# Two-layer hybrid of top-k attention, state-space scan and convolutional feed-forward

A Trainium2 kernel in Tile, and a series of changes to it. Each change is traced through the code, then its result is given.

Each of two layers runs indexed top-64 attention and a two-chunk state-space scan side by side, merges them through gates, and ends in a convolutional feed-forward block. Weights arrive in 128-row chunks on the sync queue into five `raw` slots, are split by ScalarE and VectorE into float32r high and low parts, and feed three matmuls per block into the `acc` PSUM tiles. `take` walks `order`, keeps up to three plain chunks, the one taken among them, split in `whi` and `wlo`, and places chunks listed in `early` into activation buffers that are between uses. Generators in the lanes norm, attn and scan are stepped from `take` and drained by `finish`, so most of their small matmuls and elementwise work fall between weight chunks. The framework derives waits from tile accesses and gives out slots tag by tag.

## The inputs

The reference program's inputs, by name, type and shape:

~~~text
x: float32 [1, 256, 1024]
norm_mix_w: float32 [2, 1024]
w_in: float32 [2, 1024, 9320]
ssd_conv_w: float32 [2, 4, 3072]
ssd_conv_b: float32 [2, 3072]
ssd_dt_bias: float32 [2, 32]
ssd_a_log: float32 [2, 32]
ssd_d: float32 [2, 32]
ssd_norm_w: float32 [2, 2048]
w_proj_attn: float32 [2, 1024, 1024]
w_proj_ssd: float32 [2, 2048, 1024]
w_out: float32 [2, 1024, 1024]
norm_ffn_w: float32 [2, 1024]
ffn_w_up: float32 [2, 1024, 5632]
ffn_conv_w: float32 [2, 3, 5632]
ffn_conv_b: float32 [2, 5632]
ffn_w_down: float32 [2, 2816, 1024]
norm_final_w: float32 [1024]
~~~

## The kernel

This version passes the check below.

~~~python
from contextlib import ExitStack
import numpy as np
import concourse.bass as bass
import concourse.tile as tile
from concourse import mybir
from concourse._compat import with_exitstack
F32 = mybir.dt.float32
F32R = mybir.dt.float32r
I32 = mybir.dt.int32
AF = mybir.ActivationFunctionType
OP = mybir.AluOpType
AX = mybir.AxisListType
PSUM = bass.MemoryType.PSUM
DRAM = bass.MemoryType.DRAM
P = 128
L = 2
T = 256
D = 1024
KD = D // P
NH = 8
NF = 22
XT = 24
EPS = 1e-6
SCALE = 128 ** -0.5
FILL = -3.0e38
TAKEN = -3.4e38
BIG = 1.0e30
TOPK = 64
RAW_BUFS = 5
SPLIT_BUFS = 3
_SMALL = {}
_n = 0
for _name, _w in (("nmw", L * KD), ("nfw", L * KD), ("nlw", KD), ("cw", L * 4 * XT), ("cb", L * XT),
                  ("dsk", L * 16), ("snw", L * 16), ("fw", L * 3 * 2 * NF), ("fb", L * 2 * NF),
                  ("dtb", L * 32), ("alog", L * 32)):
    _SMALL[_name] = (_n, _w)
    _n += _w
SMALL_W = _n
EARLY = {2: (12, "z0", "z1"), 3: (9, "z2", "z3"), 0: (6, "s0", "s1"), 1: (5, "s2", "s3"),
         4: (4, "x0", "x1"), 5: (3, "x2", "x3"), 6: (5, "ths", "ths"), 7: (12, "Xt", "pT")}
EARLY_MIX = {2: (20, "big0", "big0"), 3: (18, "big1", "big1"), 4: (16, "hxh", "hxh"), 5: (14, "hxl", "hxl"),
             6: (12, "ths", "ths"), 7: (10, "Xt", "pT")}
EARLY_FIRST = {}
EARLY_CONV = {}
ROPE_W = 16 * 2 + 16 * 2 + 8 * 2 + 8 * 2
@with_exitstack
def hybrid_kernel(ctx: ExitStack, tc: tile.TileContext, a: dict, out: bass.AP):
    nc = tc.nc
    const = ctx.enter_context(tc.tile_pool(name="const", bufs=1))
    wraw = ctx.enter_context(tc.tile_pool(name="wraw", bufs=RAW_BUFS))
    wsp = ctx.enter_context(tc.tile_pool(name="wsp", bufs=SPLIT_BUFS))
    act = ctx.enter_context(tc.tile_pool(name="act", bufs=1))
    tmp = ctx.enter_context(tc.tile_pool(name="tmp", bufs=2))
    psum = ctx.enter_context(tc.tile_pool(name="psum", bufs=2, space=PSUM))
    dram = ctx.enter_context(tc.tile_pool(name="dram", bufs=1, space=DRAM))
    def pst(tag, shape, bufs):
        t = psum.tile([P, 512], F32, name=tag, tag=tag, bufs=bufs)
        n = int(np.prod(shape[1:]))
        v = t[:shape[0], :n]
        if len(shape) == 3:
            v = v.rearrange("p (a b) -> p a b", a=shape[1])
        return v
    chunks, order, early = [], [], {}
    def add(src, b=8, c=128):
        order.append(len(chunks))
        chunks.append((src, b, c))
    def make_early(base, tiles):
        for e, (back, t0, t1) in tiles.items():
            early[base + e] = (t0, t1)
            if base > e:
                order.remove(base + e)
                order.insert(order.index(base - back) + 1, base + e)
    bases = []
    for l in range(L):
        bases.append(len(chunks))
        for c in range(2):
            for j in range(4):
                add(a["wi"][l, c, j], 2, 308)
        for c in range(3):
            for j in range(4):
                add(a["wq"][l, c, j], 2, 512)
        for i in range(8):
            add(a["wx"][l, i])
        for n in range(8):
            add(a["wx"][l, 8 + 2 * n])
            add(a["wx"][l, 9 + 2 * n])
            add(a["wgs"][l, n])
        for n in range(8):
            add(a["wga"][l, n])
            add(a["wpa"][l, n])
        for i in range(16):
            add(a["wz"][l, i])
        for j in range(8):
            add(a["wp1"][l, j])
        for n in range(4):
            add(a["wp2"][l, n, :, 0:8])
            add(a["wp2"][l, n, :, 8:16])
        for j in range(4):
            add(a["wo1"][l, j])
        for j in range(4):
            add(a["wo2"][l, j])
        for j in range(4):
            add(a["wu1"][l, j])
        for j in range(40):
            add(a["wu2"][l, j])
        for j in range(11):
            add(a["wd1"][l, j])
        for n in range(4):
            add(a["wd2"][l, n, :, 0:8])
            add(a["wd2"][l, n, :, 8:16])
            add(a["wd2"][l, n, :, 16:22], 6)
        make_early(len(chunks) - 12 - 11 - 44, EARLY)
    for base in bases:
        make_early(base, EARLY_MIX if base else {**EARLY_MIX, **EARLY_FIRST})
        make_early(base + 20, EARLY_CONV)
    st = {"cur": 0, "prep": 0, "dma": 0, "now": 0, "mm": None}
    lanes = {"norm": [], "attn": [], "scan": []}
    def side(lane, gen, delay):
        lanes[lane].append([st["now"] + delay, gen])
    def side_step(lane):
        q = lanes[lane]
        with tc.issue_after(st["mm"].ins):
            d = next(q[0][1], None)
        if d is None:
            q.pop(0)
        else:
            q[0][0] = st["now"] + d
    def side_steps():
        st["now"] += 1
        for lane, q in lanes.items():
            if q and q[0][0] <= st["now"]:
                side_step(lane)
    def finish(lane):
        while lanes[lane]:
            side_step(lane)
    raws, splits = {}, {}
    def load_some():
        while st["dma"] < len(order) and st["dma"] < st["prep"] + RAW_BUFS:
            i = order[st["dma"]]
            src, b, c = chunks[i]
            r = wraw.tile([P, 8 * 128], F32, name="raw", tag="raw")
            nc.sync.dma_start(r[:, :b * c].rearrange("p (b c) -> p b c", b=b), src)
            raws[i] = r[:, :b * c]
            st["dma"] += 1
    def split_tiles(j):
        if j in early:
            t0, t1 = early[j]
            if t0 == t1:
                t = act.tile([P, 2, 8 * 128], F32R, name=f"e{t0}", tag=t0)
                return [t[:, 0], t[:, 1]]
            return [(tmp if t in ("Xt", "pT") else act).tile([P, 8 * 128], F32R, name=f"e{t}", tag=t, bufs=1)
                    for t in (t0, t1)]
        return [wsp.tile([P, 8 * 128], F32R, name=t, tag=t) for t in ("whi", "wlo")]
    def take():
        i = st["cur"]
        with tc.high_priority():
            load_some()
            while st["prep"] < len(order):
                j = order[st["prep"]]
                if j not in early and sum(k not in early for k in splits) == SPLIT_BUFS:
                    break
                src, b, c = chunks[j]
                hi, lo = (t[:, :b * c] for t in split_tiles(j))
                r = raws.pop(j)
                nc.scalar.copy(out=hi, in_=r)
                nc.vector.tensor_sub(lo, r, hi.bitcast(F32))
                splits[j] = [t.rearrange("p (b c) -> p b c", b=b) for t in (hi, lo)]
                st["prep"] += 1
                load_some()
        st["cur"] += 1
        if st["mm"] is not None:
            side_steps()
        return splits.pop(i)
    ones = const.tile([P, P], F32, name="ones")
    nc.vector.memset(ones, 1.0)
    warm = const.tile([P, 1], F32, name="warm")
    nc.scalar.activation(warm, ones[:, 0:1], AF.Exp)
    small = const.tile([P, SMALL_W], F32, name="small")
    nc.scalar.dma_start(small[:, :L * KD], a["small"][:, :L * KD])
    xT = act.tile([P, KD, T], F32, name="xT")
    for k in range(0, KD, 2):
        nc.scalar.dma_start(xT[:, k:k + 2, :], a["x"][:, k:k + 2, :])
    nc.gpsimd.dma_start(small[:, L * KD:], a["small"][:, L * KD:])
    ident = const.tile([P, P], F32, name="ident")
    nc.gpsimd.dma_start(ident, a["ident"])
    tri = const.tile([P, P], F32, name="tri")
    nc.gpsimd.dma_start(tri, a["tri"])
    rope = const.tile([P, 2, ROPE_W], F32, name="rope")
    nc.gpsimd.dma_start(rope, a["rope"])
    cmask = const.tile([P, P], F32, name="cmask")
    nc.gpsimd.dma_start(cmask, a["cmask"])
    neg = const.tile([P, P], F32, name="neg")
    nc.vector.tensor_scalar(neg, cmask, -FILL, FILL, op0=OP.mult, op1=OP.add)
    def sm(name, l=None, n=None):
        o, w = _SMALL[name]
        v = small[:, o:o + w]
        if l is not None:
            v = v[:, l * (w // L):(l + 1) * (w // L)]
        return v
    half = const.tile([P, L * 5 * XT], F32, name="half")
    o0 = _SMALL["cw"][0]
    nc.vector.tensor_scalar(half, small[:, o0:o0 + L * 5 * XT], 0.5, None, op0=OP.mult)
    def cw(l, j, i):
        o = l * 4 * XT + j * XT + i
        return half[:, o:o + 1]
    def cb(l, i):
        o = L * 4 * XT + l * XT + i
        return half[:, o:o + 1]
    def fw(l, j, i):
        o = _SMALL["fw"][0] + l * 3 * 2 * NF + j * 2 * NF + i
        return small[:, o:o + 1]
    def fb(l, i):
        o = _SMALL["fb"][0] + l * 2 * NF + i
        return small[:, o:o + 1]
    def col(name, l, i):
        return sm(name, l)[:, i:i + 1]
    def rsqrt_col(src, n, scale, eps):
        m = tmp.tile([P, 8], F32, name="nm", tag="nm", bufs=2)[:, :n]
        y = tmp.tile([P, 8], F32, name="ny", tag="ny", bufs=3)[:, :n]
        t = tmp.tile([P, 8], F32, name="nt", tag="nt", bufs=2)[:, :n]
        nc.vector.tensor_scalar(m, src, scale, eps, op0=OP.mult, op1=OP.add)
        nc.vector.tensor_scalar(y.bitcast(I32), m.bitcast(I32), -0.5, float(0x5f3759df), op0=OP.mult, op1=OP.add)
        for _ in range(3):
            nc.vector.tensor_mul(t, y, y)
            nc.vector.scalar_tensor_tensor(t, t, -0.5, m, op0=OP.mult, op1=OP.mult)
            nc.vector.scalar_tensor_tensor(y, t, 1.5, y, op0=OP.add, op1=OP.mult)
        return y
    def diagonal(cols):
        dg = tmp.tile([P, 2, P], F32, name="dg", tag="dg", bufs=1)
        for c in range(2):
            nc.vector.tensor_scalar(dg[:, c, :], ident, cols[:, c:c + 1], None, op0=OP.mult)
        return dg
    def row_of(dg, ptag, pbufs, tag):
        ps = pst(ptag, [P, T], pbufs)
        nc.tensor.matmul(ps, ones, dg.rearrange("p a b -> p (a b)"), start=True, stop=True)
        r = tmp.tile([P, T], F32, name=tag, tag=tag, bufs=1)
        nc.scalar.copy(out=r, in_=ps)
        return r
    class Normed:
        def __init__(self, nw, split=True):
            self.nw = nw
            self.acc = tmp.tile([P, T], F32, name="ssq", tag="ssq", bufs=3)
            if split:
                self.h = [act.tile([P, 4, T], F32R, name=f"uh{i}", tag=t) for i, t in enumerate(("Bm", "Cm"))]
                self.l = [act.tile([P, 4, T], F32R, name=f"ul{i}", tag=t) for i, t in enumerate(("lg0", "lg1"))]
            self.split = split
        def hi(self, k):
            return self.h[k // 4][:, k % 4, :]
        def lo(self, k):
            return self.l[k // 4][:, k % 4, :]
        def ready(self, k):
            x = xT[:, k, :]
            if self.split:
                w = self.nw[:, k:k + 1]
                nc.scalar.activation(self.hi(k), x, AF.Copy, scale=w)
                nc.vector.scalar_tensor_tensor(self.lo(k), x, w, self.hi(k).bitcast(F32),
                                               op0=OP.mult, op1=OP.subtract)
            if k == 0:
                nc.scalar.activation(self.acc, x, AF.Square)
            else:
                sq = tmp.tile([P, T], F32, name="sq", tag="sq", bufs=2)
                nc.scalar.activation(sq, x, AF.Square)
                nc.gpsimd.tensor_add(self.acc, self.acc, sq)
        def scaled(self):
            h = act.tile([P, KD, T], F32R, name="hxh", tag="hxh")
            l = act.tile([P, KD, T], F32R, name="hxl", tag="hxl")
            for k in range(KD):
                t = tmp.tile([P, T], F32, name="ht", tag="ct", bufs=3)
                nc.vector.scalar_tensor_tensor(t, xT[:, k, :], self.nw[:, k:k + 1], self.row, op0=OP.mult, op1=OP.mult)
                nc.scalar.copy(out=h[:, k, :], in_=t)
                nc.vector.tensor_sub(l[:, k, :], t, h[:, k, :].bitcast(F32))
            return (lambda k: h[:, k, :]), (lambda k: l[:, k, :])
        def factor(self):
            ps = pst("sb", [P, 2], 2)
            for c in range(2):
                nc.tensor.matmul(ps[:, c:c + 1], self.acc[:, c * P:(c + 1) * P], ones[:, 0:1], start=True, stop=True)
            with tc.high_priority():
                self.cols = rsqrt_col(ps, 2, 1.0 / D, EPS)
                dg = diagonal(self.cols)
            yield 1
            self.row = row_of(dg, "sb", 2, "rrow")
    def acc_tile():
        return pst("acc", [P, T], 4)
    def feed(ps, w, hi, lo, ks, first, last):
        for j, k in enumerate(ks):
            f, e = first and j == 0, last and j == len(ks) - 1
            nc.tensor.matmul(ps, w[0][:, j, :], hi(k), start=f, stop=False)
            nc.tensor.matmul(ps, w[0][:, j, :], lo(k), start=False, stop=False)
            st["mm"] = nc.tensor.matmul(ps, w[1][:, j, :], hi(k), start=False, stop=e)
    def k_outer(n_pairs, hi, lo):
        pss = [acc_tile() for _ in range(4)]
        for j in range(n_pairs):
            wh, wl = take()
            wh = wh.rearrange("p (k n) c -> p k n c", k=2)
            wl = wl.rearrange("p (k n) c -> p k n c", k=2)
            for kk in range(2):
                for n in range(4):
                    feed(pss[n], (wh[:, kk, n:n + 1, :], wl[:, kk, n:n + 1, :]), hi, lo, [2 * j + kk],
                         j == 0 and kk == 0, j == n_pairs - 1 and kk == 1)
        return pss
    def n_outer(parts):
        ps = acc_tile()
        for i, (hi, lo, ks) in enumerate(parts):
            feed(ps, take(), hi, lo, ks, i == 0, i == len(parts) - 1)
        return ps
    nrm = Normed(sm("nmw", 0))
    for k in range(KD):
        nrm.ready(k)
    side("norm", nrm.factor(), 2)
    for l in range(L):
        tok = [act.tile([P, 8 * T], F32, name=f"big{t}", tag=f"big{t}")[:, :1856] for t in range(2)]
        V = [act.tile([P, T], F32, name=f"V{t}", tag=f"V{t}") for t in range(2)]
        wd = act.tile([P, 2, 40], F32, name="wd", tag="wd")
        def rotate(v, t, heads, dim, rot, o):
            h = rot // 2
            x = v.rearrange("p (h d) -> p h d", h=heads)
            cc = rope[:, t, o:o + rot][:, None, :].to_broadcast([P, heads, rot])
            sn = rope[:, t, o + rot:o + rot + h][:, None, :].to_broadcast([P, heads, h])
            sp = rope[:, t, o + rot + h:o + 2 * rot][:, None, :].to_broadcast([P, heads, h])
            r = tmp.tile([P, 160 * 2], F32, name="rot", tag="rot", bufs=2)[:, :heads * rot]
            r = r.rearrange("p (h d) -> p h d", h=heads)
            nc.vector.tensor_mul(r[:, :, 0:h], x[:, :, h:rot], sn)
            nc.vector.tensor_mul(r[:, :, h:rot], x[:, :, 0:h], sp)
            nc.vector.tensor_mul(x[:, :, 0:rot], x[:, :, 0:rot], cc)
            nc.vector.tensor_add(x[:, :, 0:rot], x[:, :, 0:rot], r)
        qiT = act.tile([P, 4, T], F32, name="qiT", tag="s0")
        kk4 = act.tile([P, 4, T], F32, name="kk4", tag="s1")
        kiT, kT = kk4[:, 0, :], kk4[:, 1:3, :]
        qT = [act.tile([P, 4, T], F32, name=f"qT{g}", tag=f"s{2 + g}") for g in range(2)]
        bias = [act.tile([P, (b + 1) * P], F32, name=f"bias{b}", tag=f"bias{b}") for b in range(2)]
        def index_stage():
            for t in range(2):
                s = slice(t * P, (t + 1) * P)
                rotate(tok[t][:, 0:576], t, 9, 64, 16, 64)
                kd = tmp.tile([P, 2, 64], F32, name="kd", tag="kd", bufs=1)
                nc.vector.tensor_copy(kd, tok[t][:, 512:576][:, None, :].to_broadcast([P, 2, 64]))
                yield 1
                ps = pst("sa", [P, 4, P], 2)
                for i in range(4):
                    nc.tensor.transpose(ps[:, i, :], tok[t][:, i * P:(i + 1) * P], ident)
                nc.scalar.copy(out=qiT[:, :, s], in_=ps)
                ps = pst("sa", [P, P], 2)
                nc.tensor.transpose(ps, kd.rearrange("p a b -> p (a b)"), ident)
                nc.scalar.copy(out=kiT[:, s], in_=ps)
            for b in range(2):
                yield 1
                yield from choose(b)
        def choose(b):
            qs = slice(b * P, (b + 1) * P)
            nk = (b + 1) * P
            dg = slice(b * P, nk)
            sc = tmp.tile([P, T], F32, name="sc", tag="sc", bufs=1)[:, :nk]
            for h in range(0, 8, 4):
                if h:
                    yield 1
                pss = [pst("sa", [P, 2, nk], 2) for _ in range(2)]
                for i in range(2):
                    for e in range(2):
                        hs = slice(e * 64, (e + 1) * 64)
                        nc.tensor.matmul(pss[e][:, i, :], qiT[hs, h // 2 + i, qs], kiT[hs, :nk], start=True, stop=True)
                for e in range(2):
                    rl = tmp.tile([P, 2 * T], F32, name="rl", tag="w2", bufs=2)[:, :2 * nk]
                    rl = rl.rearrange("p (a b) -> p a b", a=2)
                    nc.scalar.activation(rl, pss[e], AF.Relu)
                    for i in range(2):
                        hd = h + 2 * i + e
                        w = wd[:, b, hd:hd + 1]
                        if hd:
                            nc.vector.scalar_tensor_tensor(sc, rl[:, i, :], w, sc, op0=OP.mult, op1=OP.add)
                            continue
                        nc.vector.scalar_tensor_tensor(sc[:, dg], rl[:, i, dg], w, neg, op0=OP.mult, op1=OP.add)
                        if b:
                            nc.vector.tensor_scalar(sc[:, :P], rl[:, i, :P], w, None, op0=OP.mult)
            for i in range(TOPK // 8):
                m8 = tmp.tile([P, 8], F32, name="m8", tag="m8", bufs=2)
                nc.vector.max(out=m8, in_=sc)
                nc.vector.match_replace(out=sc, in_to_replace=m8, in_values=sc, imm_value=TAKEN)
            nc.vector.tensor_scalar(bias[b], sc, TAKEN, None, op0=OP.is_equal)
            nc.vector.tensor_mul(bias[b][:, dg], bias[b][:, dg], cmask)
            nc.vector.tensor_scalar(bias[b], bias[b], BIG, -BIG, op0=OP.mult, op1=OP.add)
        def heads_stage(o, n, dst):
            for t in range(2):
                rotate(tok[t][:, o:o + n * P], t, n, P, 32, 0)
            yield 1
            for t in range(2):
                ps = pst("sa", [P, n, P], 2)
                for i in range(n):
                    nc.tensor.transpose(ps[:, i, :], tok[t][:, o + i * P:o + (i + 1) * P], ident)
                nc.scalar.copy(out=dst[:, :, t * P:(t + 1) * P], in_=ps)
        dt = act.tile([P, 2, 32], F32, name="dt", tag="dt")
        dA = act.tile([P, 2, 32], F32, name="dA", tag="dA")
        Pc = act.tile([P, 2, 32], F32, name="Pc", tag="Pc")
        nP = act.tile([P, 2, 32], F32, name="nP", tag="nP")
        dec = act.tile([P, 32], F32, name="dec", tag="dec")
        prd = dram.tile([32, 2, P], F32, name=f"prd{l}")
        def decay_stage():
            def f64(tag):
                return tmp.tile([P, 2, 32], F32, name=tag, tag=tag, bufs=1)
            xd, u, z, z2, pl = f64("xd"), f64("u"), f64("z"), f64("z2"), f64("pl")
            ea = tmp.tile([P, 32], F32, name="ea", tag="ea", bufs=1)
            nc.scalar.activation(ea, sm("alog", l), AF.Exp)
            nc.vector.tensor_add(xd, wd[:, :, 8:40], sm("dtb", l)[:, None, :].to_broadcast([P, 2, 32]))
            nc.vector.scalar_tensor_tensor(u, xd, -1.0, xd, op0=OP.mult, op1=OP.min)
            nc.scalar.activation(u, u, AF.Exp)
            nc.vector.tensor_scalar(z, u, 2.0, None, op0=OP.add)
            nc.vector.reciprocal(z, z)
            nc.vector.tensor_mul(z, z, u)
            nc.vector.tensor_mul(z2, z, z)
            nc.vector.tensor_scalar(pl, z2, 2.0 / 17, None, op0=OP.mult)
            for n in range(15, 1, -2):
                nc.vector.scalar_tensor_tensor(pl, pl, 2.0 / n, z2, op0=OP.add, op1=OP.mult)
            nc.vector.scalar_tensor_tensor(pl, pl, 2.0, z, op0=OP.add, op1=OP.mult)
            nc.vector.scalar_tensor_tensor(dt, xd, 0.0, pl, op0=OP.max, op1=OP.add)
            nc.vector.tensor_mul(dA, dt, ea[:, None, :].to_broadcast([P, 2, 32]))
            yield 2
            ps = pst("sb", [P, 3, 32], 2)
            for c in range(2):
                nc.tensor.matmul(ps[:, c, :], tri, dA[:, c, :], start=True, stop=True)
            nc.tensor.matmul(ps[:, 2, :], ones, dA[:, 0, :], start=True, stop=True)
            nc.vector.tensor_copy(Pc, ps[:, 0:2, :])
            nc.vector.tensor_scalar(nP, Pc, -1.0, None, op0=OP.mult)
            nc.vector.tensor_sub(dec, Pc[:, 0, :], ps[:, 2, :])
            nc.scalar.activation(dec, dec, AF.Exp)
            ps = pst("sb", [32, 2, P], 2)
            for c in range(2):
                nc.tensor.matmul(ps[:, c, :], dA[:, c, :], tri, start=True, stop=True)
            pr = tmp.tile([32, 2, P], F32, name="pr", tag="rot", bufs=2)
            nc.scalar.copy(out=pr, in_=ps)
            nc.gpsimd.dma_start(prd, pr)
        for c in range(5):
            n = 308 if c < 2 else 512
            pss = [pst("acc", [P, n], 4) for _ in range(2)]
            for j in range(4):
                wh, wl = take()
                for kk in range(2):
                    k = 2 * j + kk
                    f, e = k == 0, k == KD - 1
                    for t in range(2):
                        s = slice(t * P, (t + 1) * P)
                        nc.tensor.matmul(pss[t], nrm.hi(k)[:, s], wh[:, kk, :], start=f, stop=False)
                        nc.tensor.matmul(pss[t], nrm.hi(k)[:, s], wl[:, kk, :], start=False, stop=False)
                        st["mm"] = nc.tensor.matmul(pss[t], nrm.lo(k)[:, s], wh[:, kk, :], start=False, stop=e)
            for t in range(2):
                r = nrm.cols[:, t:t + 1]
                if c == 0:
                    nc.scalar.activation(tok[t][:, 0:308], pss[t], AF.Copy, scale=r)
                elif c == 1:
                    nc.scalar.activation(tok[t][:, 308:576], pss[t][:, 0:268], AF.Copy, scale=r)
                    nc.scalar.activation(wd[:, t, :], pss[t][:, 268:308], AF.Copy, scale=r)
                elif c == 2:
                    nc.scalar.activation(tok[t][:, 1600:1856], pss[t][:, 0:256], AF.Copy, scale=r)
                    nc.scalar.activation(V[t], pss[t][:, 256:512], AF.Copy, scale=r)
                else:
                    o = 576 + (c - 3) * 512
                    nc.scalar.activation(tok[t][:, o:o + 512], pss[t], AF.Copy, scale=r)
            if c == 1:
                side("attn", index_stage(), 1)
                side("scan", decay_stage(), 1)
            elif c == 2:
                side("attn", heads_stage(1600, 2, kT), 1)
            elif c > 2:
                side("attn", heads_stage(576 + (c - 3) * 512, 4, qT[c - 3]), 1)
        finish("norm")
        hi, lo = nrm.scaled()
        aH = [act.tile([P, 4, T], F32R, name=f"aH{g}", tag=f"z{g}") for g in range(2)]
        aL = [act.tile([P, 4, T], F32R, name=f"aL{g}", tag=f"z{2 + g}") for g in range(2)]
        lgs, pTs = {}, {}
        def weights(b, g):
            qs, nk = slice(b * P, (b + 1) * P), (b + 1) * P
            lg = act.tile([P, 4 * T], F32, name="lg", tag=f"lg{g}")[:, :4 * nk]
            lg = lgs[b, g] = lg.rearrange("p (a b) -> p a b", a=4)
            mx = tmp.tile([P, 4], F32, name="mx", tag="mx", bufs=2)
            for h in range(0, 4, 2):
                ps = pst("sa", [P, 2, nk], 2)
                for e in range(2):
                    nc.tensor.matmul(ps[:, e, :], qT[g][:, h + e, qs], kT[:, g, :nk], start=True, stop=True)
                for e in range(2):
                    nc.vector.tensor_tensor_reduce(lg[:, h + e, :], ps[:, e, :], bias[b], scale=SCALE, scalar=FILL,
                                                   op0=OP.add, op1=OP.max, accum_out=mx[:, h + e:h + e + 1])
            nc.vector.tensor_scalar(mx, mx, -1.0, None, op0=OP.mult)
            su = tmp.tile([P, 4], F32, name="su", tag="su", bufs=2)
            for h in range(4):
                nc.scalar.activation(lg[:, h, :], lg[:, h, :], AF.Exp, bias=mx[:, h:h + 1],
                                     accum_out=su[:, h:h + 1])
            nc.vector.reciprocal(su, su)
            for h in range(4):
                nc.scalar.activation(lg[:, h, :], lg[:, h, :], AF.Copy, scale=su[:, h:h + 1])
        def weights_t(b, g):
            pT = pTs[b, g] = tmp.tile([P, 2, 4, P], F32, name="pT", tag="pT", bufs=1)
            for kt in range(b + 1):
                ps = pst("sa", [P, 4, P], 2)
                for h in range(4):
                    nc.tensor.transpose(ps[:, h, :], lgs[b, g][:, h, kt * P:(kt + 1) * P], ident)
                nc.scalar.copy(out=pT[:, kt], in_=ps)
        def values(b, g):
            qs = slice(b * P, (b + 1) * P)
            ps = pst("sa", [P, 4, P], 2)
            for kt in range(b + 1):
                nc.tensor.matmul(ps, V[kt][:, g * P:(g + 1) * P], pTs[b, g][:, kt], start=kt == 0, stop=kt == b)
            nc.scalar.copy(out=aH[g][:, :, qs], in_=ps)
            nc.vector.tensor_sub(aL[g][:, :, qs], ps, aH[g][:, :, qs].bitcast(F32))
        def attention():
            weights(0, 0)
            yield 2
            weights(0, 1)
            yield 2
            weights_t(0, 0)
            yield 2
            values(0, 0)
            weights(1, 0)
            yield 2
            weights_t(0, 1)
            yield 2
            values(0, 1)
            weights(1, 1)
            yield 2
            weights_t(1, 0)
            yield 2
            values(1, 0)
            yield 2
            weights_t(1, 1)
            yield 2
            values(1, 1)
        side("attn", attention(), 1)
        def conv_tile(i, dst):
            ps = n_outer([(hi, lo, range(KD))])
            v = tmp.tile([P, T], F32, name="cv", tag="cv", bufs=3)
            nc.scalar.activation(v, ps, AF.Identity, scale=cw(l, 3, i), bias=cb(l, i))
            for j in range(1, 4):
                nc.vector.scalar_tensor_tensor(v[:, j:], ps[:, :T - j], cw(l, 3 - j, i), v[:, j:],
                                               op0=OP.mult, op1=OP.add)
            th = tmp.tile([P, T], F32, name="ct", tag="ct", bufs=3)
            nc.scalar.activation(th, v, AF.Tanh)
            nc.vector.scalar_tensor_tensor(dst, th, 1.0, v, op0=OP.add, op1=OP.mult)
        def gate(t):
            ps = n_outer([(hi, lo, range(KD))])
            nc.scalar.activation(t, ps, AF.Tanh, scale=0.5)
            return t
        ths = act.tile([P, KD, T], F32, name="ths", tag="ths")
        Bm = act.tile([P, 4, T], F32, name="Bm", tag="Bm")
        Cm = act.tile([P, 4, T], F32, name="Cm", tag="Cm")
        xs = [None] * 4
        for g in range(4):
            conv_tile(16 + g, Bm[:, g, :])
            conv_tile(20 + g, Cm[:, g, :])
        def scan(g):
            heads = slice(8 * g, 8 * g + 8)
            bc = act.tile([P, 8, 2, P], F32, name="bc", tag=f"big{g % 2}")
            nc.gpsimd.dma_start(bc.rearrange("p a b c -> p (a b c)"),
                                prd[heads].rearrange("a b c -> (a b c)")[None, :].to_broadcast([P, 8 * T]))
            yield 1
            cbm = tmp.tile([P, 2, P], F32, name="cbm", tag="cbm", bufs=2)
            Xt = tmp.tile([P, 2, 8, 64], F32, name="Xt", tag="Xt", bufs=1)
            def turn(c):
                ps = pst("sb", [P, 4, P], 2)
                for i in range(4):
                    nc.tensor.transpose(ps[:, i, :], xs[g][:, i, c * P:(c + 1) * P], ident)
                nc.vector.tensor_mul(Xt[:, c], ps.rearrange("p a (b c) -> p (a b) c", b=2),
                                     dt[:, c, heads][:, :, None].to_broadcast([P, 8, 64]))
            def decays(c):
                E = bc[:, :, c, :]
                for h in range(8):
                    nc.scalar.activation(E[:, h, :], E[:, h, :], AF.Relu, bias=nP[:, c, 8 * g + h:8 * g + h + 1])
                nc.scalar.activation(E, E, AF.Exp, scale=-1.0)
            def masked(c):
                E = bc[:, :, c, :]
                nc.vector.tensor_mul(E, E, cbm[:, c, :][:, None, :].to_broadcast([P, 8, P]))
            def within(c):
                ps = pst("sb", [P, 4, P], 2)
                for h in range(8):
                    nc.tensor.matmul(ps[64 * (h % 2):64 * (h % 2) + 64, h // 2, :], Xt[:, c, h, :], bc[:, h, c, :],
                                     start=True, stop=True)
                for i in range(4):
                    y = xs[g][:, i, c * P:(c + 1) * P]
                    nc.vector.scalar_tensor_tensor(y, y, col("dsk", l, 4 * g + i), ps[:, i, :], op0=OP.mult, op1=OP.add)
            ps = pst("sb", [P, 2, P], 2)
            for c in range(2):
                s = slice(c * P, (c + 1) * P)
                nc.tensor.matmul(ps[:, c, :], Bm[:, g, s], Cm[:, g, s], start=True, stop=True)
            nc.vector.tensor_mul(cbm, ps, tri[:, None, :].to_broadcast([P, 2, P]))
            turn(0)
            Xd = tmp.tile([P, 8, 64], F32, name="Xd", tag="w2", bufs=2)
            nc.vector.tensor_mul(Xd, Xt[:, 0], dec[:, heads][:, :, None].to_broadcast([P, 8, 64]))
            decays(0)
            yield 1
            turn(1)
            ps = pst("sb", [P, P], 2)
            nc.tensor.transpose(ps, Bm[:, g, 0:P], ident)
            bt = tmp.tile([P, P], F32, name="bt", tag="bt", bufs=1)
            nc.scalar.copy(out=bt, in_=ps)
            masked(0)
            eo = tmp.tile([P, 4, P], F32, name="eo", tag="w2", bufs=2)
            bv = bc.rearrange("p (a e) b c -> p a e b c", e=2)
            for e in range(2):
                hs = slice(64 * e, 64 * e + 64)
                nc.scalar.activation(eo[hs], bv[hs, :, e, 1, :], AF.Exp, scale=-1.0)
            decays(1)
            yield 1
            ps = pst("sb", [P, 512], 2)
            nc.tensor.matmul(ps, bt, Xd.rearrange("p a b -> p (a b)"), start=True, stop=True)
            stt = tmp.tile([P, 4, P], F32, name="stt", tag="w2", bufs=2)
            nc.scalar.copy(out=stt, in_=ps.rearrange("p (a b) -> p a b", a=4))
            within(0)
            masked(1)
            yield 1
            ps = pst("sb", [P, 4, P], 2)
            for i in range(4):
                nc.tensor.matmul(ps[:, i, :], stt[:, i, :], Cm[:, g, P:T], start=True, stop=True)
            nc.vector.tensor_mul(eo, ps, eo)
            yield 1
            within(1)
            nc.vector.tensor_add(xs[g][:, :, P:T], xs[g][:, :, P:T], eo)
        for g in range(4):
            xs[g] = act.tile([P, 4, T], F32, name=f"xs{g}", tag=f"x{g}")
            for i in range(4):
                conv_tile(4 * g + i, xs[g][:, i, :])
                if i % 2:
                    gate(ths[:, 2 * g + i // 2, :])
            side("scan", scan(g), 1)
        finish("attn")
        mgs = [act.tile([P, 4, T], F32, name=f"mg{g}", tag=f"lg{g}") for g in range(2)]
        mg = [mgs[n // 4][:, n % 4, :] for n in range(8)]
        for n in range(8):
            th = gate(tmp.tile([P, T], F32, name="gv", tag="cv", bufs=3))
            ps = n_outer([(lambda k: aH[k // 4][:, k % 4, :], lambda k: aL[k // 4][:, k % 4, :], range(8))])
            nc.vector.scalar_tensor_tensor(mg[n], th, 1.0, ps, op0=OP.add, op1=OP.mult)
        bH, bL = [None] * 4, [None] * 4
        def gated_norm(g, y, acc):
            ps = pst("sb", [P, 2], 2)
            for c in range(2):
                nc.tensor.matmul(ps[:, c:c + 1], acc[:, c * P:(c + 1) * P], ones[:, 0:1], start=True, stop=True)
            with tc.high_priority():
                dg = diagonal(rsqrt_col(ps, 2, 1.0 / 512, 4 * EPS))
            yield 1
            row = row_of(dg, "sb", 2, "grow")
            bH[g] = act.tile([P, 4, T], F32R, name=f"bH{g}", tag=f"x{g}")
            bL[g] = act.tile([P, 4, T], F32R, name=f"bL{g}", tag=f"s{g}")
            for i in range(4):
                nc.vector.scalar_tensor_tensor(y[:, i, :], y[:, i, :], col("snw", l, 4 * g + i), row,
                                               op0=OP.mult, op1=OP.mult)
                nc.scalar.copy(out=bH[g][:, i, :], in_=y[:, i, :])
                nc.vector.tensor_sub(bL[g][:, i, :], y[:, i, :], bH[g][:, i, :].bitcast(F32))
        finish("scan")
        for g in range(4):
            y = act.tile([P, 4, T], F32, name=f"y{g}", tag=f"z{g}")
            for i in range(4):
                ps = n_outer([(hi, lo, range(KD))])
                th = tmp.tile([P, T], F32, name="zt", tag="ct", bufs=3)
                nc.scalar.activation(th, ps, AF.Tanh, scale=0.5)
                nc.vector.scalar_tensor_tensor(y[:, i, :], th, 1.0, ps, op0=OP.add, op1=OP.mult)
                nc.vector.tensor_mul(y[:, i, :], y[:, i, :], xs[g][:, i, :])
                sq = tmp.tile([P, T], F32, name="sq", tag="sq", bufs=2)
                if i == 0:
                    acc = tmp.tile([P, T], F32, name="ssq", tag="ssq", bufs=3)
                    nc.scalar.activation(acc, y[:, i, :], AF.Square)
                else:
                    nc.scalar.activation(sq, y[:, i, :], AF.Square)
                    nc.gpsimd.tensor_add(acc, acc, sq)
            side("norm", gated_norm(g, y, acc), 3)
        mH = act.tile([P, KD, T], F32R, name="mH", tag="big0")
        mL = act.tile([P, KD, T], F32R, name="mL", tag="big1")
        bh = lambda k: bH[k // 4][:, k % 4, :]
        bl = lambda k: bL[k // 4][:, k % 4, :]
        def merge(n, ps):
            t = ths[:, n, :]
            nc.vector.scalar_tensor_tensor(t, t, 1.0, ps, op0=OP.add, op1=OP.mult)
            nc.vector.tensor_add(mg[n], mg[n], t)
            nc.scalar.copy(out=mH[:, n, :], in_=mg[n])
            nc.vector.tensor_sub(mL[:, n, :], mg[n], mH[:, n, :].bitcast(F32))
        for n, ps in enumerate(k_outer(8, bh, bl)):
            merge(n, ps)
        for n in range(4, 8):
            merge(n, n_outer([(bh, bl, range(0, 8)), (bh, bl, range(8, 16))]))
        mh = lambda k: mH[:, k, :]
        ml = lambda k: mL[:, k, :]
        nrm = Normed(sm("nfw", l))
        def residual(n, ps, scale):
            nc.vector.scalar_tensor_tensor(xT[:, n, :], ps, scale, xT[:, n, :], op0=OP.mult, op1=OP.add)
            nrm.ready(n)
        for n, ps in enumerate(k_outer(4, mh, ml)):
            residual(n, ps, 0.5)
        for n in range(4, 8):
            residual(n, n_outer([(mh, ml, range(8))]), 0.5)
        side("norm", nrm.factor(), 2)
        tags = [f"{t}{g}" for t in "szx" for g in range(4)]
        fH = [act.tile([P, 4, T], F32R, name=f"fH{g}", tag=tags[2 * g]) for g in range(6)]
        fL = [act.tile([P, 4, T], F32R, name=f"fL{g}", tag=tags[2 * g + 1]) for g in range(6)]
        def ffn_conv(uu, i):
            v = tmp.tile([P, T], F32, name="cv", tag="cv", bufs=3)
            nc.scalar.activation(v, uu, AF.Identity, scale=fw(l, 2, i), bias=fb(l, i))
            for j in range(1, 3):
                nc.vector.scalar_tensor_tensor(v[:, j:], uu[:, :T - j], fw(l, 2 - j, i), v[:, j:],
                                               op0=OP.mult, op1=OP.add)
            return v
        def pair(i, pg, pv):
            g = ffn_conv(pg, i)
            sg = tmp.tile([P, T], F32, name="ct", tag="ct", bufs=3)
            nc.scalar.activation(sg, g, AF.Silu)
            v = ffn_conv(pv, NF + i)
            nc.vector.tensor_mul(v, v, sg)
            h = fH[i // 4][:, i % 4, :]
            nc.scalar.copy(out=h, in_=v)
            nc.vector.tensor_sub(fL[i // 4][:, i % 4, :], v, h.bitcast(F32))
        def times_factor(ps):
            t = tmp.tile([P, T], F32, name="cu", tag="cu", bufs=4)
            nc.vector.tensor_mul(t, ps, nrm.row)
            return t
        pss = k_outer(4, nrm.hi, nrm.lo)
        finish("norm")
        us = [times_factor(ps) for ps in pss]
        hi, lo = nrm.scaled()
        pair(0, us[0], us[1])
        pair(1, us[2], us[3])
        for i in range(2, 4):
            pg = times_factor(n_outer([(nrm.hi, nrm.lo, range(8))]))
            pair(i, pg, times_factor(n_outer([(nrm.hi, nrm.lo, range(8))])))
        for i in range(4, NF):
            pg = n_outer([(hi, lo, range(8))])
            pv = n_outer([(hi, lo, range(8))])
            pair(i, pg, pv)
        fh = lambda k: fH[k // 4][:, k % 4, :]
        fl = lambda k: fL[k // 4][:, k % 4, :]
        last = l == L - 1
        nrm = Normed(sm("nlw") if last else sm("nmw", l + 1), not last)
        for n, ps in enumerate(k_outer(11, fh, fl)):
            residual(n, ps, 1.0)
        for n in range(4, 8):
            ps = n_outer([(fh, fl, range(0, 8)), (fh, fl, range(8, 16)), (fh, fl, range(16, 22))])
            residual(n, ps, 1.0)
        side("norm", nrm.factor(), 3)
    finish("norm")
    for k in range(KD):
        nc.vector.scalar_tensor_tensor(xT[:, k, :], xT[:, k, :], nrm.nw[:, k:k + 1], nrm.row,
                                       op0=OP.mult, op1=OP.mult)
    for k in range(0, KD, 4):
        nc.sync.dma_start(out[:, k:k + 4, :], xT[:, k:k + 4, :])
def _n_outer(w):
    l, k, n = w.shape
    return np.ascontiguousarray(w.reshape(l, k // P, P, n // P, P).transpose(0, 3, 2, 1, 4))
def _k_outer(w):
    l, k, n = w.shape
    return np.ascontiguousarray(w.reshape(l, k // 256, 2, P, n // P, P).transpose(0, 1, 3, 2, 4, 5)
                                ).reshape(l, k // 256, P, 2 * n // P, P)
def _wide(w, n):
    l, k, m = w.shape
    return np.ascontiguousarray(w.reshape(l, k // 256, 2, P, m // n, n).transpose(0, 4, 1, 3, 2, 5))
def _feat(v):
    v = np.asarray(v)
    v = v.reshape(*v.shape[:-1], v.shape[-1] // P, P)
    return np.moveaxis(v, -1, 0).reshape(P, -1)
def _rope():
    def table(rot):
        inv = np.float32(500000.0) ** (-np.arange(0, rot, 2, dtype=np.float32) / np.float32(rot))
        ang = np.arange(T, dtype=np.float32)[:, None] * inv.astype(np.float32)[None, :]
        c, s = np.cos(ang), np.sin(ang)
        return np.concatenate([c, c, -s, s], axis=1)
    t = np.concatenate([table(32), table(16)], axis=1).astype(np.float32)
    return np.ascontiguousarray(t.reshape(2, P, ROPE_W).transpose(1, 0, 2))
def kernel(**inputs):
    import concourse.bacc as bacc
    from concourse.bass_utils import run_bass_kernel_spmd
    i = {k: np.asarray(v) for k, v in inputs.items()}
    w = i["w_in"]
    up = i["ffn_w_up"].reshape(L, D, 2, NF, P).transpose(0, 1, 3, 2, 4).reshape(L, D, 2 * NF * P)
    arrays = {
        "x": np.ascontiguousarray(i["x"][0].reshape(T, KD, P).transpose(2, 1, 0)),
        "wi": _wide(np.concatenate([w[:, :, 1536:2120], w[:, :, 7240:7272]], axis=2), 308),
        "wq": _wide(w[:, :, 0:1536], 512)[:, [2, 0, 1]],
        "wx": _n_outer(w[:, :, 4168:7240])[:, [16, 20, 17, 21, 18, 22, 19, 23] + list(range(16))],
        "wz": _n_outer(w[:, :, 2120:4168]),
        "wga": _n_outer(w[:, :, 7272:8296]),
        "wgs": _n_outer(w[:, :, 8296:9320]),
        "wpa": _n_outer(i["w_proj_attn"]),
        "wp1": _k_outer(i["w_proj_ssd"][:, :, :512]),
        "wp2": _n_outer(i["w_proj_ssd"][:, :, 512:]),
        "wo1": _k_outer(i["w_out"][:, :, :512]),
        "wo2": _n_outer(i["w_out"][:, :, 512:]),
        "wu1": _k_outer(up[:, :, :512]),
        "wu2": _n_outer(up[:, :, 512:]),
        "wd1": _k_outer(i["ffn_w_down"][:, :, :512]),
        "wd2": _n_outer(i["ffn_w_down"][:, :, 512:]),
        "small": np.concatenate([
            _feat(i["norm_mix_w"]), _feat(i["norm_ffn_w"]), _feat(i["norm_final_w"]),
            _feat(i["ssd_conv_w"]), _feat(i["ssd_conv_b"]), _feat(np.repeat(i["ssd_d"], 64, axis=1)),
            _feat(i["ssd_norm_w"]), _feat(i["ffn_conv_w"]), _feat(i["ffn_conv_b"]),
            np.broadcast_to(i["ssd_dt_bias"].reshape(1, -1), (P, L * 32)),
            np.broadcast_to(i["ssd_a_log"].reshape(1, -1), (P, L * 32))], axis=1),
        "ident": np.eye(P, dtype=np.float32),
        "tri": np.triu(np.ones((P, P), np.float32)),
        "cmask": np.tril(np.ones((P, P), np.float32)),
        "rope": _rope(),
    }
    nc = bacc.Bacc("TRN2", target_bir_lowering=False, num_devices=1)
    feeds, args = {}, {}
    for name, v in arrays.items():
        v = np.ascontiguousarray(v)
        feeds[f"in_{name}_dram"] = v
        args[name] = nc.dram_tensor(f"in_{name}_dram", v.shape, mybir.dt.from_np(v.dtype), kind="ExternalInput").ap()
    out = nc.dram_tensor("out_0_dram", (P, KD, T), F32, kind="ExternalOutput").ap()
    with tile.TileContext(nc, schedule_with_timeline_sim=True) as tc:
        hybrid_kernel(tc, args, out)
    r = run_bass_kernel_spmd(nc, [feeds], core_ids=[0])
    y = np.asarray(r.results[0]["out_0_dram"])
    return np.ascontiguousarray(y.transpose(2, 1, 0)).reshape(1, T, D)
~~~

## The check

Each version is built for the chip and then run in the instruction-level simulator with its race detector on. The run must end, and the outputs must be finite and agree with the reference within bounds. A version can fail by a data race (a PSUM bank conflict among them), a semaphore race, a deadlock, NaN or inf, wrong values, a read of memory that it has not written, or a refusal by the build. The simulator fills memory that was never written with NaN and refuses most reads of bytes that still belong to an earlier tile. Tile gives a tile its slot at its first write; tiles of one tag take their slots in the order in which the code first writes them, while other ready work may be reordered; a deadlock over slots is found when the kernel is built.

## Change 1, to the kernel above

~~~diff
--- before.py
+++ after.py
@@ -41,7 +41,6 @@
 EARLY_MIX = {2: (20, "big0", "big0"), 3: (18, "big1", "big1"), 4: (16, "hxh", "hxh"), 5: (14, "hxl", "hxl"),
              6: (12, "ths", "ths"), 7: (10, "Xt", "pT")}
 EARLY_FIRST = {}
-EARLY_CONV = {}
 ROPE_W = 16 * 2 + 16 * 2 + 8 * 2 + 8 * 2
 @with_exitstack
 def hybrid_kernel(ctx: ExitStack, tc: tile.TileContext, a: dict, out: bass.AP):
@@ -67,7 +66,7 @@
     def make_early(base, tiles):
         for e, (back, t0, t1) in tiles.items():
             early[base + e] = (t0, t1)
-            if base > e:
+            if base:
                 order.remove(base + e)
                 order.insert(order.index(base - back) + 1, base + e)
     bases = []
@@ -112,7 +111,6 @@
         make_early(len(chunks) - 12 - 11 - 44, EARLY)
     for base in bases:
         make_early(base, EARLY_MIX if base else {**EARLY_MIX, **EARLY_FIRST})
-        make_early(base + 20, EARLY_CONV)
     st = {"cur": 0, "prep": 0, "dma": 0, "now": 0, "mm": None}
     lanes = {"norm": [], "attn": [], "scan": []}
     def side(lane, gen, delay):
@@ -469,15 +467,15 @@
             qs, nk = slice(b * P, (b + 1) * P), (b + 1) * P
             lg = act.tile([P, 4 * T], F32, name="lg", tag=f"lg{g}")[:, :4 * nk]
             lg = lgs[b, g] = lg.rearrange("p (a b) -> p a b", a=4)
-            mx = tmp.tile([P, 4], F32, name="mx", tag="mx", bufs=2)
             for h in range(0, 4, 2):
                 ps = pst("sa", [P, 2, nk], 2)
                 for e in range(2):
                     nc.tensor.matmul(ps[:, e, :], qT[g][:, h + e, qs], kT[:, g, :nk], start=True, stop=True)
-                for e in range(2):
-                    nc.vector.tensor_tensor_reduce(lg[:, h + e, :], ps[:, e, :], bias[b], scale=SCALE, scalar=FILL,
-                                                   op0=OP.add, op1=OP.max, accum_out=mx[:, h + e:h + e + 1])
-            nc.vector.tensor_scalar(mx, mx, -1.0, None, op0=OP.mult)
+                nc.vector.scalar_tensor_tensor(lg[:, h:h + 2, :], ps, SCALE,
+                                               bias[b][:, None, :].to_broadcast([P, 2, nk]),
+                                               op0=OP.mult, op1=OP.add)
+            mx = tmp.tile([P, 4], F32, name="mx", tag="mx", bufs=2)
+            nc.vector.tensor_reduce(mx, lg, axis=AX.X, op=OP.max, negate=True)
             su = tmp.tile([P, 4], F32, name="su", tag="su", bufs=2)
             for h in range(4):
                 nc.scalar.activation(lg[:, h, :], lg[:, h, :], AF.Exp, bias=mx[:, h:h + 1],
~~~

It drops the empty EARLY_CONV table, tests `if base:` in make_early, and replaces the fused tensor_tensor_reduce in weights with a two-head scalar_tensor_tensor followed by one negated tensor_reduce. Two things are to be checked: whether scalar_tensor_tensor leaves SCALE times ps plus bias[b] in lg for both heads of each pair, and whether mx holds minus each head's row maximum when Exp reads it.

Per pair of heads, two matmuls fill `ps[:, 0, :]` and `ps[:, 1, :]` of one "sa" bank. At nk = 256 that is 512 fp32 columns, a full bank. Each has start=True; the Trainium skill's "PSUM — Partial Sum Buffer" page says this clears written-bits and leaves data, so head h survives the second matmul. The new instruction reads ps and `bias[b]` broadcast to [P, 2, nk], one PSUM and one SBUF operand, which that page allows. Mult by SCALE, then add, goes to `lg[:, h:h + 2, :]`, and h = 0, 2 covers all four heads.

`tensor_reduce` runs after the loop over lg as [P, 4, nk]; axis X leaves [P, 4], and `negate=True` replaces the product with -1.0. The old seed FILL lies below every lg entry, whose bias is 0 or -BIG, so the maximum is the same. The four Exp calls read this one mx, ordered by its write.

In make_early, base is 0, 108, 175 or 283 and e at most 7, so both tests agree.

Verdict: it passes the check.

Result: the version passed the check.

## Change 2, to the kernel above

~~~diff
--- before.py
+++ after.py
@@ -28,6 +28,7 @@
 TOPK = 64
 RAW_BUFS = 5
 SPLIT_BUFS = 3
+FIRST_PAIRS = 5
 _SMALL = {}
 _n = 0
 for _name, _w in (("nmw", L * KD), ("nfw", L * KD), ("nlw", KD), ("cw", L * 4 * XT), ("cb", L * XT),
@@ -36,8 +37,8 @@
     _SMALL[_name] = (_n, _w)
     _n += _w
 SMALL_W = _n
-EARLY = {2: (12, "z0", "z1"), 3: (9, "z2", "z3"), 0: (6, "s0", "s1"), 1: (5, "s2", "s3"),
-         4: (4, "x0", "x1"), 5: (3, "x2", "x3"), 6: (5, "ths", "ths"), 7: (12, "Xt", "pT")}
+EARLY = {2: (18, "z0", "z1"), 3: (14, "z2", "z3"), 0: (6, "s0", "s1"), 1: (4, "s2", "s3"),
+         4: (12, "x0", "x1"), 5: (10, "x2", "x3"), 6: (3, "ths", "ths"), 7: (22, "Xt", "pT")}
 EARLY_MIX = {2: (20, "big0", "big0"), 3: (18, "big1", "big1"), 4: (16, "hxh", "hxh"), 5: (14, "hxl", "hxl"),
              6: (12, "ths", "ths"), 7: (10, "Xt", "pT")}
 EARLY_FIRST = {}
~~~

It adds an unused constant FIRST_PAIRS and changes how far ahead of the FFN most EARLY chunks are loaded and split. Two things are to be checked: whether the early splits into x0 to x3 can get their slots without blocking the matmuls that still read bH there, and whether gated_norm's last reads of y in z0 to z3 precede the early splits that reuse those tags.

Layer 0's FFN starts at chunk 108, so in `order` 112 now follows 96 and 113 follows 98. Take i splits plain chunks up to i + 2 and any early one directly behind. The split of 112 into x0, x1 is thus emitted at take 94, that of 113 into x2, x3 at take 96. The wp2 matmuls read bH[0] and bH[1] until chunk 98, bH[2] and bH[3] until 99, so both splits wait for slots, while other ready work may pass them. The run 112, 97, 98, 113, 99 is five loads for RAW_BUFS = 5, and 97 to 99 split into `whi` and `wlo`, which early chunks never use. Those matmuls finish, bH is released, and the splits follow.

gated_norm(g) starts three takes after its last wz chunk and ends one later: takes 75, 79, 83 and 87. Its copy and tensor_sub there are the last reads of y. Chunk 110 is split into z0, z1 at take 88, and 111 into z2, z3 at take 92, after them. The other moved splits, 115, 109 and 114, come at takes 84, 102 and 103, after the last reads in Xt and pT, in s2 and s3, and in ths. Layer 1 adds 175 to every number.

Verdict: it passes the check.

Result: the version passed the check.

## Change 3, on top of change 1

~~~diff
--- before.py
+++ after.py
@@ -28,6 +28,7 @@
 TOPK = 64
 RAW_BUFS = 5
 SPLIT_BUFS = 3
+FIRST_PAIRS = 5
 _SMALL = {}
 _n = 0
 for _name, _w in (("nmw", L * KD), ("nfw", L * KD), ("nlw", KD), ("cw", L * 4 * XT), ("cb", L * XT),
@@ -36,8 +37,8 @@
     _SMALL[_name] = (_n, _w)
     _n += _w
 SMALL_W = _n
-EARLY = {2: (12, "z0", "z1"), 3: (9, "z2", "z3"), 0: (6, "s0", "s1"), 1: (5, "s2", "s3"),
-         4: (4, "x0", "x1"), 5: (3, "x2", "x3"), 6: (5, "ths", "ths"), 7: (12, "Xt", "pT")}
+EARLY = {2: (18, "z0", "z1"), 3: (14, "z2", "z3"), 0: (6, "s0", "s1"), 1: (4, "s2", "s3"),
+         4: (12, "x0", "x1"), 5: (10, "x2", "x3"), 6: (3, "ths", "ths"), 7: (22, "Xt", "pT")}
 EARLY_MIX = {2: (20, "big0", "big0"), 3: (18, "big1", "big1"), 4: (16, "hxh", "hxh"), 5: (14, "hxl", "hxl"),
              6: (12, "ths", "ths"), 7: (10, "Xt", "pT")}
 EARLY_FIRST = {}
~~~

It moves most EARLY chunks to different distances ahead of the FFN's first chunk and adds a constant FIRST_PAIRS that nothing reads. Two things are to be checked: whether the raw, whi and wlo slots keep turning over while an early split waits for its destination, and whether the remaining reads of bH in x0 to x3 can complete without depending on the early splits that reuse those tags.

With base 108, `order` holds 96, 112, 97, 98, 113, 99, 100. The splits of 112 and 113 are emitted at takes 94 and 96, ahead in code of matmuls that still read x0 to x3. Other ready work may pass a waiting early split, which keeps one raw tile, so two of the five raw slots are held and three remain, exactly enough for 97, 98 and 99. `split_tiles` sends early chunks to activation tags, and the test against SPLIT_BUFS counts plain chunks only, so the three `whi` and three `wlo` slots turn over as each chunk's matmuls end.

The remaining bH reads are chunks 94, 96, 98 for x0, x1 and 95, 97, 99 for x2, x3. Each matmul needs its own chunk's `whi` and `wlo`, bH, bL and one of four acc tiles. `merge` frees acc using ths, mg, mH and mL, and the early split into ths, chunk 114, is emitted at take 103, after merge(7). Chunks 112 and 113 are first read by the FFN's pair 2. No reader of bH waits for them, so the waiting chain has no circle. The other moved splits, 115, 110, 111, 109 and 114, come at takes 84, 88, 92, 102 and 103, after the last reads of the earlier tiles in their tags.

Verdict: it passes the check.

Result: the version passed the check.
